# A change to a kernel

A Trainium2 kernel in raw Bass. Each change is traced through the code before it is run; then its result is given, and at the end why.

## The inputs

From the reference program:

~~~python
D_MODEL = 1024
BATCH = 1
SEQ = 256
DEPTH = 2
N_RET_HEADS = 4
RET_HEAD_DIM = 128
RET_WIDTH = N_RET_HEADS * RET_HEAD_DIM
POOL_WINDOWS = (2, 4, 8, 16)
POOL_GROUP_DIM = 128
POOL_WIDTH = len(POOL_WINDOWS) * POOL_GROUP_DIM
MIX_WIDTH = RET_WIDTH + POOL_WIDTH
IN_WIDTH = 4 * RET_WIDTH + POOL_WIDTH
CHUNK = 128
ROPE_BASE = 10000.0
CONV_WIDTH = 31
D_FF = -(-8 * D_MODEL // (3 * 256)) * 256
EPS = 1e-6
N_EVEN = (DEPTH + 1) // 2
N_ODD = DEPTH // 2
N_MIXERS = 2
CONV_WIDTH_2 = 3
HEAD_DIM = 64
N_Q_HEADS = D_MODEL // HEAD_DIM
N_KV_HEADS = 4
GROUP = N_Q_HEADS // N_KV_HEADS
WINDOW = 128
BLOCK = 128
D_FF_2 = ((8 * D_MODEL // 3 + 255) // 256) * 256
QKV_WIDTH = (N_Q_HEADS + 2 * N_KV_HEADS) * HEAD_DIM
N_CONV_LAYERS = (DEPTH + 1) // 2
N_ATTN_LAYERS = DEPTH // 2
_drawn_inputs = setup_inputs
def setup_inputs(seed=0):
    out = dict(first_inputs(seed))
    for name, value in second_inputs(seed + 1).items():
        if name != "x":
            out[name + "_2"] = value
    return out
def setup_inputs(seed=0):
    import zlib
    import numpy as np
    out = dict(_drawn_inputs(seed))
    spreads = {}
    factors = {'conv_b_pw1': 7.315,
     'conv_b_dw': 3.604,
     'conv_ln_b': 7.818,
     'conv_b_pw2': 4.713,
     'attn_q_gain_2': 5.508,
     'attn_k_gain_2': 7.588,
     'attn_sinks_2': 74.83}
    for name, (base, spread) in spreads.items():
        noise = np.random.default_rng([zlib.crc32(name.encode()), seed]).standard_normal(out[name].shape)
        drawn = base * np.exp(spread * noise) if base else spread * noise
        out[name] = __import__('jax').numpy.asarray(drawn.astype(out[name].dtype))
    for name, factor in factors.items():
        out[name] = (out[name] * factor).astype(out[name].dtype)
    return out
~~~

## The kernel

This version passes the check below. Parts that the changes do not touch are left out, as marked.

~~~python
from contextlib import ExitStack
import numpy as np
import concourse.bass as bass
from concourse import mybir
F32 = mybir.dt.float32
F32R = mybir.dt.float32r
I32 = mybir.dt.int32
ALU = mybir.AluOpType
ACT = mybir.ActivationFunctionType
AX = mybir.AxisListType
P = 128
D = 1024
T = 256
KD = D // P
FF = 2816
KF = FF // P
EPS = 1e-6
PIECE = 1024
CHUNK = 2 * PIECE
# ... lines 20 to 25 stand in the diff
N_CONF = 4
N_SHORT = 4
N_ATT = 6
COLS = {}
_at = 0
for _name, _n in (("mix_g", 16), ("inv", 1), ("sgn", 1), ("ffn_g", 16), ("fin_g", 8), ("ret_g", 4), ("pool_s", 4), ("b_pw1", 16),
                  ("w_dw", 256), ("b_dw", 8), ("ln_g", 8), ("ln_b", 8), ("b_pw2", 8), ("w_c3", 24),
                  ("mix2_g", 16), ("ffn2_g", 16), ("q_g", 1), ("k_g", 1)):
    COLS[_name] = _at
    _at += _n
NCOL = _at
FIRST_COLS = 18
C_ID, C_DEC, C_NEG, C_COR, C_MASK = 0, 128, 128 + 1024, 1536, 1600
NCONST = 1632
# ... lines 40 to 48 left out
G_QK, G_V, G_U, G_G, G_MO = 0, 64, 96, 128, 160
# ... lines 50 to 52 left out
TILES = 2944
# ... lines 54 to 56 left out
def _marks():
    at = set(range(7, TILES, 8))
    for g in G_FFN:
        at |= {g + UP_TILES + KF * (n + 1) - 1 for n in range(KD)}
    for g, n_outer in ((G_MO, N_RET), (G_PW2, N_CONF), (G_CO, N_SHORT), (G_WO, N_ATT)):
        at |= {g + 8 * n_outer + (8 - n_outer) * (j + 1) - 1 for j in range(KD)}
    return at
MARKS = _marks()
MARKED = list(np.cumsum([g in MARKS for g in range(TILES)]))
def upto(g):
    assert g in MARKS
    return int(MARKED[g])
# ... lines 69 to 91 left out
def x_done(i, k):
    return KD * i + k + 1
# ... lines 94 to 103 left out
def att_banks():
# ... lines 105 to 113 left out
    at = {key: free[n % 4] for n, key in enumerate(order)}
    before = {key: order[n - 4] if n >= 4 else None for n, key in enumerate(order)}
    return at, before
# ... lines 117 to 119 left out
        self.sem, self.n = sem, 0
# ... lines 121 to 124 left out
def model_kernel(nc, w, poolw, xT, pos, cols, rows, consts, shifts, out):
    ctx = ExitStack()
    with ctx:
        def sb(name, shape, dt=F32):
            return ctx.enter_context(nc.sbuf_tensor(name, shape, dt))
        def sem(name):
            return ctx.enter_context(nc.semaphore(name))
        raw_t = sb("raw_t", [P, RAW, CHUNK])
        hi_t = sb("hi_t", [P, RING, PIECE], F32R)
        lo_t = sb("lo_t", [P, RING, PIECE], F32R)
        h = sb("h", [P, KD, T])
        x2 = sb("x2", [P, KD, 2, T], F32R)
        f2 = sb("f2", [P, KF, 2, T], F32R)
        xh, xl, fh, fl = x2[:, :, 0, :], x2[:, :, 1, :], f2[:, :, 0, :], f2[:, :, 1, :]
        cst = sb("cst", [P, NCONST])
        col = sb("col", [P, NCOL])
        row = sb("row", [P, NROW])
        pw = sb("pw", [P, 4, P])
        one = sb("one", [P, P])
# ... lines 144 to 147 left out
        sq = sb("sq", [P, 2, T])
        dg4 = sb("dg", [P, 4, P])
        st = sb("st", [P, 6, 2])
        ssum2 = sb("ssum2", [P, T])
        gg = sb("gg", [P, KD])
# ... lines 153 to 162 stand in the diff
        s_dg, s_spread, s_rbc = sem("dg"), sem("spread"), sem("rbc")
        s_fh, s_fl = sem("fh"), sem("fl")
        dv, pl = Own(sem("dve_own")), Own(sem("pool_own"))
        def colv(name, i):
            return col[:, COLS[name] + i:COLS[name] + i + 1]
        def scratch(off, n):
            return scr[:, off:off + n]
        GAIN = {0: ("mix_g", 0), 1: ("ffn_g", 0), 2: ("mix_g", 8), 3: ("ffn_g", 8),
# ... lines 171 to 190 stand in the diff
                if 0 <= c - G_PW1 // 16 - 5 < KD:
                    send_unit(e, c - G_PW1 // 16 - 5)
                load_chunk(e, c)
            for n in range(KD):
                e.wait_ge(s_h, h_done(8, n))
                e.dma_start(out[:, n, :], h[:, n, :]).then_inc(s_out, 16)
            e.wait_ge(s_out, 16 * KD)
# ... lines 198 to 207 stand in the diff
                e.wait_ge(s_tiles, upto(8 * (p - RING) + 7))
            e.activation(hi_t[:, p % RING, :], raw_of(p), ACT.Copy).then_inc(s_hi, 1)
        def split_lo(e, p):
            if p >= RING:
                e.wait_ge(s_tiles, upto(8 * (p - RING) + 7))
# ... lines 213 to 219 stand in the diff
                hi_next[0] += 1
        def lo_to(e, c):
            while lo_next[0] < PIECES and 8 * (lo_next[0] - 3) + 3 <= c:
                split_lo(e, lo_next[0])
                lo_next[0] += 1
        def act_xh(e, i, k):
            if i:
                e.wait_ge(s_h, h_done(i, k))
            e.activation(xh[:, k, :], h[:, k, :], ACT.Copy, scale=gain(i, k)).then_inc(s_xh, 1)
        def dve_xl(e, i, k):
            e.wait_ge(s_xh, x_done(i, k))
            e.scalar_tensor_tensor(xl[:, k, :], h[:, k, :], gain(i, k), xh[:, k, :].bitcast(F32), ALU.mult,
                                   ALU.subtract).then_inc(s_xl, 1)
        def act_square(e, i, k):
            two = i == 4
            for n, (dst, by) in enumerate(((ssum, {}), (ssum2, {"scale": colv("fin_g", k)}))[:1 + two]):
                if k == 0:
                    if i and n == 0:
                        e.wait_ge(s_col_sums, i)
                    e.activation(dst[:, :], h[:, 0, :], ACT.Square, **by).then_inc(s_sq, 1)
                else:
                    add = ADD_AT[i] + (k - 1) * (1 + two) + n
                    if add >= 2:
                        e.wait_ge(s_ssum, add - 1)
                    e.activation(sq[:, add % 2, :], h[:, k, :], ACT.Square, **by).then_inc(s_sq, 1)
# ... lines 245 to 256 left out
        def piece(e, g):
            p, r = divmod(g, 8)
            return p % RING, r
        def tile(e, g, dst, k, parts, first, last, arrives=None):
            slot, r = piece(e, g)
            c = slice(r * P, (r + 1) * P)
            if r == 0:
                e.wait_ge(s_hi, g // 8 + 1)
            if arrives:
                e.wait_ge(*arrives[0])
            e.matmul(dst, hi_t[:, slot, c], parts[:, k, 0, :], start=first, stop=False, skip_group_check=True)
            if arrives:
                e.wait_ge(*arrives[1])
            e.matmul(dst, hi_t[:, slot, c], parts[:, k, 1, :], start=False, stop=False, skip_group_check=True)
            if r == 0:
                e.wait_ge(s_lo, g // 8 + 1)
            m = e.matmul(dst, lo_t[:, slot, c], parts[:, k, 0, :], start=False, stop=last, skip_group_check=True)
            if g in MARKS:
                m.then_inc(s_tiles, 1)
        def broad_run(e, g, to, ks, parts, last_k, arrives=None):
            n, at = len(to), g // 8 + 1
            if g % 8 == 0:
                e.wait_ge(s_hi, at)
            for j in range(n):
# ... lines 281 to 284 left out
                e.matmul(halves(banks[:, to[j], :]), hi_t[:, slot, r * P:(r + 1) * P], parts[:, ks[j], :, :],
                         start=ks[j] == 0, stop=False, skip_group_check=True)
            if g % 8 == 0:
                e.wait_ge(s_lo, at)
            for j in range(n):
                slot, r = piece(e, g + j)
                m = e.matmul(banks[:, to[j], 0:T], lo_t[:, slot, r * P:(r + 1) * P], parts[:, ks[j], 0, :],
                             start=False, stop=ks[j] == last_k, skip_group_check=True)
                assert j == n - 1 or g + j not in MARKS
            if g + n - 1 in MARKS:
                m.then_inc(s_tiles, 1)
        def strip(e, g, dsts, k, first, last, arrives=None):
            slot, r = piece(e, g)
            c = slice(r * P, (r + 4) * P)
            for i in range(2):
                t = slice(i * P, (i + 1) * P)
                if r == 0 and i == 0:
                    e.wait_ge(s_hi, g // 8 + 1)
                if arrives and i == 0:
                    e.wait_ge(*arrives[0])
                e.matmul(dsts[i], xh[:, k, t], hi_t[:, slot, c], start=first, stop=False, skip_group_check=True)
                if arrives and i == 0:
                    e.wait_ge(*arrives[1])
                e.matmul(dsts[i], xl[:, k, t], hi_t[:, slot, c], start=False, stop=False, skip_group_check=True)
                if r == 0 and i == 0:
                    e.wait_ge(s_lo, g // 8 + 1)
                m = e.matmul(dsts[i], xh[:, k, t], lo_t[:, slot, c], start=False, stop=last, skip_group_check=True)
            if g + 3 in MARKS:
                m.then_inc(s_tiles, 1)
        def x_of(i, k):
            return (s_xh, x_done(i, k)), (s_xl, x_done(i, k))
        def f_of(s, n):
            return (s_fh, f_done(s, n)), (s_fl, f_done(s, n))
        def plain(e, dst, lhs, rhs, start=True, stop=True):
            return e.matmul(dst, lhs, rhs, start=start, stop=stop, skip_group_check=True)
        def pe_col_sums(e, i):
            ps = banks[:, rms_bank(i), :]
            e.wait_ge(s_ssum, squares_in(i))
            for n, sums in enumerate((ssum, ssum2)[:2 if i == 4 else 1]):
                for a in range(2):
                    m = plain(e, ps[:, 2 * n + a:2 * n + a + 1], sums[:, a * P:(a + 1) * P], one[:, 0:1])
            m.then_inc(s_col_sums, 1)
        def dve_mean(e, i):
            e.wait_ge(s_col_sums, i + 1)
            m = e.tensor_scalar(st[:, 0, :], banks[:, rms_bank(i), 0:2], 1.0 / D, EPS, ALU.mult, ALU.add)
            if i == 4:
                m = e.tensor_scalar(st[:, 2, :], banks[:, rms_bank(i), 2:4], 1.0 / D, None, ALU.mult)
            m.then_inc(s_mean, 1)
        def pool_pow(e, i):
            e.wait_ge(s_mean, i + 1)
            e.tensor_tensor(st[:, 1, :], st[:, 0, :], mh[:, 0:2], ALU.pow).then_inc(s_pow, 1)
        def dve_dg(e, i):
            e.wait_ge(s_pow, i + 1)
            for n in range(4 if i == 4 else 2):
                src = st[:, 3 if i == 4 and n < 2 else 1, n % 2:n % 2 + 1]
                e.tensor_scalar(dg4[:, n, :], ident, src, None, ALU.mult).then_inc(s_dg, 1)
        def pe_spread(e, i):
            n = 4 if i == 4 else 2
            e.wait_ge(s_dg, DG_AT[i] + n)
            plain(e, banks[:, rms_bank(i), 0:n * P], one[:, :],
# ... lines 345 to 354 left out
        def pair_of(u, half):
            return banks[:, PAIRS[u % 3]:PAIRS[u % 3] + 2, half * T:(half + 1) * T]
        def pe_ffn(e, f):
            i, g0, s = 2 * f + 1, G_FFN[f], 2 * f + 1
            for k in range(KD):
                both = [PAIRS[v] + t for v in range(WIDE) for t in range(2)]
                broad_run(e, g0 + 4 * k, both, [k] * 4, x2, KD - 1, lambda k: x_of(i, k))
            for u in range(WIDE, KF):
                if u >= len(PAIRS):
                    e.wait_ge(s_up, KF * f + u - len(PAIRS) + 1)
                for t in range(2):
                    if u == 2 and t == 0:
                        pe_col_sums(e, i)
                    broad_run(e, g0 + 16 * u + 8 * t, [PAIRS[u % 3] + t] * KD, range(KD), x2, KD - 1)
# ... lines 369 to 380 left out
        def dve_ffn(e, f):
# ... lines 382 to 385 left out
            def low(u):
                e.wait_ge(s_fh, f_done(s, u))
                e.tensor_tensor(fl[:, u, :], m_ring[u % 2], fh[:, u, :].bitcast(F32), ALU.subtract).then_inc(s_fl, 1)
# ... lines 389 to 391 left out
            lo_to(e, g0 + 32)
# ... lines 393 to 396 left out
            lo_to(e, g0 + 48)
            dve_rbc(e, i)
            for u in range(KF):
                c = g0 + max(16 * (u + 1), 48)
                lo_to(e, c)
# ... lines 402 to 406 left out
                lo_to(e, c + 3)
                if u:
                    gate(u - 1)
                    lo_to(e, c + (11 if u > 1 else 3))
                    low(u - 1)
            gate(KF - 1)
            lo_to(e, g0 + UP_TILES + 19)
            low(KF - 1)
            for n in range(KD):
                c = g0 + UP_TILES + KF * (n + 1)
                lo_to(e, c)
                e.wait_ge(s_tiles, upto(c - 1))
# ... lines 419 to 422 left out
                if i + 1 < 8:
                    if n < KD - 1:
                        lo_to(e, c + 10)
                    dve_xl(e, i + 1, n)
                    if n < KD - 1:
                        lo_to(e, c + 18)
                    dve_square(e, i + 1, n)
        def act_ffn(e, f):
            i, g0, s = 2 * f + 1, G_FFN[f], 2 * f + 1
            def high(u):
                e.wait_ge(s_gated, KF * f + u + 1)
                e.activation(fh[:, u, :], m_ring[u % 2], ACT.Copy).then_inc(s_fh, 1)
            def side(u):
                e.wait_ge(s_tiles, upto(g0 + 16 * max(u, 1) + 15))
                if u >= 2:
                    e.wait_ge(s_up, KF * f + u - 1)
                e.activation(halves(b_ring[u % 2]), pair_of(u, 1), ACT.Copy).then_inc(s_side, 1)
            hi_to(e, g0 + 32)
            side(0)
            side(1)
            for u in range(KF):
                c = g0 + max(16 * (u + 1), 48)
                hi_to(e, c)
                if u >= WIDE:
                    side(u)
                hi_to(e, c + 3)
# ... lines 449 to 452 left out
                if u:
                    high(u - 1)
                    hi_to(e, c + (11 if u > 1 else 3))
            high(KF - 1)
            hi_to(e, g0 + UP_TILES + 19)
            for n in range(KD):
                c = g0 + UP_TILES + KF * (n + 1)
                hi_to(e, c)
                if i + 1 < 8:
                    act_xh(e, i + 1, n)
                    if n < KD - 1:
                        hi_to(e, c + 10)
                    act_square(e, i + 1, n)
# ... lines 466 to 473 left out
        def pe_out_blocks(e, s, g0, n_outer, order, first, last):
            for b in range(first, last):
# ... lines 476 to 480 left out
        def dve_out(e, s, g0, n_outer, bias=None):
            i = s + 1
            def parts(pair):
# ... lines 484 to 486 left out
            for pair in range(4):
                c = g0 + 8 * n_outer + (8 - n_outer) * (2 * pair + 2)
                lo_to(e, c)
                e.wait_ge(s_tiles, upto(c - 1))
# ... lines 491 to 498 left out
                if pair:
                    parts(pair - 1)
            parts(3)
        def act_out(e, s, g0, n_outer):
            i = s + 1
            for pair in range(4):
                c = g0 + 8 * n_outer + (8 - n_outer) * (2 * pair + 2)
                hi_to(e, c)
                for j in (2 * pair, 2 * pair + 1):
# ... lines 508 to 545 stand in the diff
            e.wait_ge(dv.sem, n)
            n = dv.mark(e.tensor_scalar(w1, w0, colv("inv", 0), None, ALU.mult))
            e.wait_ge(dv.sem, n)
# ... lines 549 to 556 stand in the diff
                n = dv.mark(e.scalar_tensor_tensor(w1, kk, -c, w1, ALU.mult, ALU.add))
            dve_square(e, 0, 4)
            e.wait_ge(dv.sem, n)
            n = dv.mark(e.tensor_scalar(kk, w1, HALF_PI, float(-TWO_PI), ALU.is_gt, ALU.mult))
            dve_square(e, 0, 5)
            e.wait_ge(dv.sem, n)
            n = dv.mark(e.scalar_tensor_tensor(w0, w1, HALF_PI, kk, ALU.add, ALU.add))
            dve_square(e, 0, 6)
            e.wait_ge(dv.sem, n)
# ... lines 566 to 575 stand in the diff
        vt = scratch(14 * T, 4 * T).rearrange("p (a b) -> p a b", a=2)
        gs = scratch(18 * T, 4 * T).rearrange("p (a b) -> p a b", a=4)
        up = scratch(22 * T, 4 * UPW).rearrange("p (a b) -> p a b", a=4)
        R0 = 22 * T + 4 * UPW
        ta = [scratch(R0 + n * 512, 512) for n in range(2)]
# ... lines 581 to 584 left out
        wide = [scratch(R1, UPW), scratch(R1 + UPW, UPW)]
        y_ap = [cos, sin, cosr, sinr]
        oT, o2 = qk[:, 0:4, :], qk[:, 4:8, :]
        gst = up[:, 0, 0:16]
        assert R1 + 4 * 384 <= SCR
        s_swap, s_qk, s_v, s_u, s_win, s_y = sem("swap"), sem("qk"), sem("v"), sem("u"), sem("win"), sem("y")
# ... lines 591 to 607 stand in the diff
                e.wait_ge(s_qk, u + 1)
                for t in range(2):
                    for k in range(KD):
                        tile(e, G_U + 16 * u + 8 * t + k, banks[:, u, t * T:(t + 1) * T], k, x2, k == 0, k == KD - 1)
            for u in range(2):
                e.wait_ge(s_qk, u + 3)
                for t in range(2):
                    for k in range(KD):
                        c = 16 * u + 8 * t + k
                        tile(e, G_G + c, banks[:, 2 + u, t * T:(t + 1) * T], k, x2, k == 0, k == KD - 1)
# ... lines 618 to 629 left out
            for half in range(2):
                ps = banks[:, 6 + half, :]
                e.wait_ge(s_pw, 16)
                e.wait_ge(s_y, 2 * half + 2)
                for a in range(2):
                    gi = 2 * half + a
# ... lines 636 to 639 left out
            for pr in range(2):
                e.wait_ge(s_oT, pr + 1)
                plain(e, banks[:, pr, :], one[:, :], oT[:, 2 * pr:2 * pr + 2, :]).then_inc(s_mu, 1)
                pe_out_blocks(e, 0, G_MO, N_RET, RET_ORDER, 4 + 8 * pr, 12 + 8 * pr)
            e.wait_ge(s_fl, f_done(0, 1))
            for hd in range(4):
                e.wait_ge(s_osq, hd // 2 + 1)
                for a in range(2):
                    m = plain(e, banks[:, 6, 2 * hd + a:2 * hd + a + 1], o2[:, hd, a * P:(a + 1) * P], one[:, 0:1])
# ... lines 649 to 651 left out
            for pr in range(2):
                e.wait_ge(s_d, pr + 1)
                plain(e, banks[:, pr, :], one[:, :], dgs[:, pr * 512:(pr + 1) * 512]).then_inc(s_gsp, 1)
            pe_out_blocks(e, 0, G_MO, N_RET, RET_ORDER, 32, 40)
            pe_out_rest(e, 0, G_MO, N_RET, RET_ORDER)
        def pe_head_scores(e, hd):
            ps = banks[:, 4 + hd, :]
            e.wait_ge(s_qk, 3 + hd // 2)
            if hd == 0:
                e.wait_ge(s_v, 2)
# ... lines 662 to 668 stand in the diff
            e.activation(cos, w0, ACT.Sin).then_inc(s_sines, 1)
# ... lines 670 to 676 stand in the diff
                e.activation(tb[u % 2][64:128], ps[0:64], ACT.Copy).then_inc(s_swap, 1)
            for u, c in zip(range(2), (156, 160)):
                hi_to(e, c)
                e.wait_ge(s_g, u + 1)
                e.activation(gs[:, 2 * u:2 * u + 2, :], halves(ta[u]), ACT.Silu).then_inc(s_gs, 1)
            for half in range(2):
                e.wait_ge(s_pp, half + 1)
                for a in range(2):
                    gi = 2 * half + a
                    e.activation(fh[:, 4 + gi, :], banks[:, 6 + half, a * T:(a + 1) * T], ACT.Copy,
                                 scale=colv("pool_s", gi)).then_inc(s_fh, 1)
            for pr in range(2):
                hi_to(e, G_MO + 4 + 8 * pr)
                e.wait_ge(s_d, pr + 1)
                e.activation(o2[:, 2 * pr:2 * pr + 2, :], oT[:, 2 * pr:2 * pr + 2, :], ACT.Square).then_inc(s_osq, 1)
            hi_to(e, G_MO + 32)
            for hd in range(4):
# ... lines 694 to 709 stand in the diff
                if u == 0:
                    e.wait_ge(dv.sem, tables)
                e.tensor_tensor(halves(ta[u % 2]), halves(ps), stretch(cosr, 1, 2), ALU.mult)
                n = dv.mark(e.tensor_tensor(halves(tb[u % 2]), halves(tb[u % 2]), stretch(sinr, 1, 2), ALU.mult))
                e.wait_ge(dv.sem, n)
                e.tensor_tensor(qk[:, 2 * u:2 * u + 2, :], halves(ta[u % 2]), halves(tb[u % 2]), ALU.add).then_inc(s_qk, 1)
            lo_to(e, 96)
            e.wait_ge(s_tiles, upto(G_V + 31))
            for a in range(2):
                e.tensor_scalar(vt[:, a, :], banks[:, 4 + a, :], st[:, 1, a:a + 1], None, ALU.mult).then_inc(s_v, 1)
            for u in range(2):
                c = G_U + 16 * (u + 1)
                lo_to(e, c)
                e.wait_ge(s_tiles, upto(c - 1))
# ... lines 724 to 726 left out
            for gi in range(4):
                e.wait_ge(s_win, gi + 1)
                e.scalar_tensor_tensor(y_ap[gi], wide[(0, 0, 1, 1)[gi]][:, 16:UPW], 1.0 / (2 << gi), up[:, gi, 16:UPW],
                                       ALU.mult, ALU.subtract).then_inc(s_y, 1)
            e.wait_ge(s_y, 4)
            for hd in range(4):
                lo_to(e, G_G + 4 + 8 * hd)
                e.wait_ge(s_scores, hd + 1)
                ps = banks[:, 4 + hd, :]
                dec = cst[:, C_DEC + T * hd:C_DEC + T * hd + T]
                e.tensor_tensor(sT[:, hd, 0:T], ps[:, 0:T], dec, ALU.mult)
                e.tensor_tensor(sT[:, hd, T:T + P], ps[:, T:T + P], dec[:, 0:P], ALU.mult).then_inc(s_sT, 1)
            for u, c in zip(range(2), (156, 160)):
                lo_to(e, c)
                e.wait_ge(s_tiles, upto(G_G + 16 * u + 15))
# ... lines 742 to 746 left out
            for half in range(2):
                e.wait_ge(s_fh, f_done(0, 2 * half + 1))
                for a in range(2):
                    gi = 2 * half + a
                    e.scalar_tensor_tensor(fl[:, 4 + gi, :], banks[:, 6 + half, a * T:(a + 1) * T], colv("pool_s", gi),
                                           fh[:, 4 + gi, :].bitcast(F32), ALU.mult, ALU.subtract).then_inc(s_fl, 1)
            for pr in range(2):
                lo_to(e, G_MO + 4 + 8 * pr)
# ... lines 755 to 757 left out
            lo_to(e, G_MO + 20)
            e.wait_ge(s_var, 1)
            e.tensor_scalar(gst[:, 0:8], banks[:, 6, 0:8], 1.0 / P, EPS, ALU.mult, ALU.add).then_inc(s_gmean, 1)
            lo_to(e, G_MO + 27)
# ... lines 762 to 765 left out
            lo_to(e, G_MO + 32)
            def low(hd):
                e.wait_ge(s_fh, f_done(0, 4 + hd))
                e.tensor_tensor(fl[:, hd, :], oT[:, hd, :], fh[:, hd, :].bitcast(F32), ALU.subtract).then_inc(s_fl, 1)
# ... lines 770 to 782 left out
        def pool_retention(e):
# ... lines 784 to 786 left out
            at = 0
            e.wait_ge(s_cst, 16)
            for gi in range(4):
                e.wait_ge(s_u, gi // 2 + 1)
                cur = up[:, gi, :]
                for s in range(gi + 1):
                    sh = 1 << s
                    low = 2 * sh - 1
                    dst = wide[at % 2]
                    if read[at % 2]:
                        e.wait_ge(s_y, read[at % 2])
                    e.wait_ge(pl.sem, pl.n)
                    pl.mark(e.tensor_tensor(dst[:, low:UPW], cur[:, low:UPW], cur[:, low - sh:UPW - sh], ALU.add))
                    read[at % 2] = 0
                    cur = dst
                    at += 1
                e.wait_ge(pl.sem, pl.n)
                e.tensor_tensor(cur[:, 16:32], cur[:, 16:32], cst[:, C_COR + 16 * gi:C_COR + 16 * gi + 16],
                                ALU.mult).then_inc(s_win, 1)
                read[(at - 1) % 2] = gi + 1
# ... lines 807 to 823 left out
        diags = [scratch(C4 + n * PIECE, PIECE).rearrange("p (a b c) -> p a b c", a=4, b=8) for n in range(NS)]
        assert C4 + NS * PIECE <= SCR
        cb = pw[:, :, :].rearrange("p a b -> p (a b)")
        shift, sum_d = ssum2[:, :], rb2[:, :]
        mask = cst[:, C_MASK:C_MASK + 32]
# ... lines 829 to 836 left out
        def c_pair(u, half):
            return banks[:, CPAIRS[u % 3]:CPAIRS[u % 3] + 2, half * T:(half + 1) * T]
# ... lines 839 to 856 left out
        def pe_conformer(e):
            for u in range(KD):
# ... lines 859 to 870 left out
                if u == 5:
                    e.wait_ge(s_dw, 2)
                    plain(e, banks[:, CONV_BANKS[1], 0:T], one[:, :], dw[:, 0, :], True, False)
                    plain(e, banks[:, CONV_BANKS[1], 0:T], one[:, :], dw[:, 1, :], False, True).then_inc(s_cpart, 1)
# ... lines 875 to 913 left out
        def act_conformer(e):
            def squares(first, n):
                if first == 0:
                    e.wait_ge(s_cen, 1)
                else:
                    e.wait_ge(s_dw, first + 1)
                if first >= NQ:
                    e.wait_ge(s_run, 2 * max(1, first - NQ))
                e.activation(dsq[:, first % NQ:first % NQ + n, :], dw[:, first:first + n, :], ACT.Square).then_inc(s_csq, 1)
            for u in range(KD):
                c = G_PW1 + 16 * (u + 1)
                hi_to(e, c)
                e.wait_ge(s_tiles, upto(c - 1))
                if u:
                    e.wait_ge(s_cup, u)
                e.activation(halves(cb), c_pair(u, 1), ACT.Copy).then_inc(s_cside, 1)
# ... lines 930 to 947 left out
            for j in range(KD):
# ... lines 949 to 956 left out
                e.activation(fh[:, j, :], dsq[:, j % NQ, :], ACT.Copy).then_inc(s_fh, 1)
        def dve_conformer(e):
# ... lines 959 to 981 left out
            def take(u):
# ... lines 983 to 986 left out
                else:
                    e.scalar_tensor_tensor(dw[:, u, :], ps, colv("b_dw", u), shift, ALU.add, ALU.subtract).then_inc(s_dw, 1)
            def gather(u, at, last=False):
                e.wait_ge(s_dw, u + 1)
                n = [e.tensor_tensor(sum_d, sum_d, dw[:, u, :], ALU.add)]
                e.wait_ge(s_csq, at)
# ... lines 993 to 1008 left out
            for u in range(2, KD):
# ... lines 1010 to 1022 left out
                if u == 5:
# ... lines 1024 to 1026 left out
                    e.tensor_tensor(dw[:, 0:2, :], dw[:, 0:2, :], stretch(shift, 1, 2), ALU.subtract).then_inc(s_cen, 1)
# ... lines 1028 to 1053 left out
            e.scalar_tensor_tensor(st[:, 0, :], st[:, 3, :], EPS, st[:, 4, :], ALU.add, ALU.subtract).then_inc(s_cmean, 1)
# ... lines 1055 to 1072 left out
        def low(e, j):
            e.wait_ge(s_fh, f_done(2, j))
            e.tensor_tensor(fl[:, j, :], dsq[:, j % NQ, :], fh[:, j, :].bitcast(F32), ALU.subtract).then_inc(s_fl, 1)
        def pool_conformer(e):
            e.wait_ge(s_fl, f_done(1, KF - 1))
            e.memset(scr[:, 0:NU * US_C], 0.0).then_inc(s_cpad, 1)
            pool_pow(e, 2)
            e.wait_ge(s_cmean, 1)
            e.tensor_tensor(st[:, 1, :], st[:, 0, :], mh[:, 0:2], ALU.pow).then_inc(s_cpow, 1)
# ... lines 1082 to 1109 left out
        def pe_short_spread(e):
            e.wait_ge(s_dg, DG_AT[4] + 4)
            plain(e, banks[:, RMS_BANK, :], one[:, :], dg4[:, :, :].rearrange("p a b -> p (a b)")).then_inc(s_spread, 1)
        def short_c(u):
            return G_CI + max(24 * (u // 2) + (16, 24)[u % 2], 48)
        def act_short(e):
            for u in range(16):
                j = u // 2
                hi_to(e, short_c(u))
                if u % 2 == 0:
# ... lines 1120 to 1122 left out
                    e.activation(sy_r[j % 2], su_r[j % 2][:, 6:6 + T], ACT.Copy, scale=colv("w_c3", j)).then_inc(s_stap, 1)
                else:
                    hi_to(e, short_c(u) + 3)
                    e.wait_ge(s_sgate, j + 1)
                    e.activation(fh[:, j, :], sc_r[j % 2], ACT.Copy).then_inc(s_fh, 1)
        def dve_short(e):
# ... lines 1129 to 1138 left out
            for u in range(16):
# ... lines 1140 to 1143 left out
                e.wait_ge(s_tiles, upto(G_CI + 24 * j + (15, 23)[u % 2]))
# ... lines 1145 to 1156 left out
                else:
# ... lines 1158 to 1164 left out
                    e.tensor_tensor(fl[:, j, :], sc_r[j % 2], fh[:, j, :].bitcast(F32), ALU.subtract).then_inc(s_fl, 1)
                    e.scalar_tensor_tensor(h[:, j, :], h[:, j, :], colv("fin_g", j), r1b, ALU.mult, ALU.mult).then_inc(s_res, 1)
            e.wait_ge(s_res, KD)
        def pool_short(e):
# ... lines 1169 to 1182 left out
            e.tensor_tensor(st[:, 1, :], st[:, 3, :], st[:, 5, :], ALU.mult).then_inc(s_pow, 1)
# ... lines 1184 to 1305 left out
        def act_q_copy(e, t, ps):
            e.wait_ge(s_tq, t + 1)
            e.activation(qT[:, 2 * t:2 * t + 2, :], halves(ps), ACT.Copy, scale=qg).then_inc(s_qT, 1)
        def act_exps(e, p):
            s, nm, den = sc[p % 3], small[p % 3][:, 0:4], small[p % 3][:, 4:8]
            e.wait_ge(s_nm, p + 1)
            for c in range(4):
                part, odd = c // 2, c % 2
# ... lines 1314 to 1316 left out
        def act_attention(e):
# ... lines 1318 to 1334 left out
            for half in range(2):
                e.wait_ge(s_tk, half + 1)
# ... lines 1337 to 1342 left out
            for p in range(8):
# ... lines 1344 to 1346 left out
                e.activation(pT[p % 2][:, 0, :], banks[:, ATT_BANK["w", p, 0], 0:384], ACT.Copy).then_inc(s_pTa, 1)
# ... lines 1348 to 1364 left out
        def dve_attention(e):
# ... lines 1366 to 1389 left out
            e.wait_ge(s_tiles, upto(G_KV + 31))
            for a, b in enumerate((6, 2)):
                e.tensor_scalar(kv[:, a, :], banks[:, b, :], st[:, 1, a:a + 1], None, ALU.mult).then_inc(s_kv, 1)
# ... lines 1393 to 1405 left out
            e.wait_ge(s_tiles, upto(G_Q1 + 31))
            q_scale(1)
            for p in range(8):
# ... lines 1409 to 1428 left out
                for odd in range(2):
                    r = slice(64 * odd, 64 * odd + 64)
                    m = e.tensor_tensor(halves(fl[r, p, :]), by_head[:, :, odd, :], halves(fh[r, p, :].bitcast(F32)),
                                        ALU.subtract)
# ... lines 1433 to 1452 left out
        def dve_divide(e, p):
# ... lines 1454 to 1457 left out
            for c in range(4):
                part, odd = c // 2, c % 2
                span = s[:, odd, 1:129] if part == 0 else s[:, odd, 129:385]
# ... lines 1461 to 1543 left out
def kernel(**inputs):
# ... lines 1545 to 1549 left out
    def tiles(w):
        k, n = w.shape
        return w.reshape(k // 128, 128, n // 128, 128).transpose(1, 2, 0, 3)
    def strips(w):
        k, n = w.shape
        return w.reshape(k // 128, 128, n // 512, 512).transpose(1, 2, 0, 3)
    def flat(t):
        return t.reshape(128, -1)
    def wide(t, n):
        return _np.concatenate([flat(t[:, 0:n].transpose(0, 2, 1, 3)), flat(t[:, n:])], axis=1)
    def outer(w, order, n):
        t = tiles(w)[:, :, list(order), :]
        return _np.concatenate([flat(t[:, :, 0:n].transpose(0, 2, 1, 3)), flat(t[:, :, n:])], axis=1)
    def mixed(*parts):
        t = _np.stack(parts, axis=2)
        return t.reshape(128, -1, *t.shape[3:])
    w_in = a["ret_w_in"][0]
    c_in = a["conv_w_in_2"][0]
    qkv = a["attn_w_qkv_2"][0]
    pw1 = a["conv_w_pw1"][0]
# ... lines 1570 to 1576 stand in the diff
    parts += ffn(a["ffn_w_gate"][1], a["ffn_w_up"][1], a["ffn_w_down"][1])
    parts += [flat(mixed(tiles(c_in[:, 0:1024]), tiles(c_in[:, 2048:3072]), tiles(c_in[:, 1024:2048]))),
              outer(a["conv_w_out_2"][0], range(8), N_SHORT)]
    parts += ffn(gu2[0][:, 0:2816], gu2[0][:, 2816:], a["ffn_w_down_2"][0])
    parts += [flat(strips(qkv[:, 0:512])), flat(strips(qkv[:, 1024:1536])), flat(strips(qkv[:, 512:1024])), outer(a["attn_w_o_2"][0], range(8), N_ATT)]
    parts += ffn(gu2[1][:, 0:2816], gu2[1][:, 2816:], a["ffn_w_down_2"][1])
    w = _np.concatenate(parts, axis=1)
    w = _np.ascontiguousarray(w.reshape(128, -1, CHUNK).transpose(1, 0, 2))
# ... lines 1585 to 1598 left out
    pos = _np.ascontiguousarray(_np.broadcast_to(a["positions"].reshape(1, 256), (128, 256)))
    xT = _np.ascontiguousarray(a["x"][0].T.reshape(8, 128, 256).transpose(1, 0, 2))
# ... lines 1601 to 1617 left out
    arrays = {"w": w, "poolw": poolw, "xT": xT, "pos": pos, "cols": cols, "rows": rows, "consts": c}
# ... lines 1619 to 1626 left out
~~~

## The check

Each version is built for the chip and then run in the instruction-level simulator with its race detector on. The run must end, and the outputs must be finite and agree with the reference within bounds. A version can fail by a data race, a semaphore race, a deadlock, NaN or inf, wrong values, a read of memory that it has not written, or a refusal by the build. The simulator fills memory that was never written with NaN and refuses most reads of bytes that still belong to an earlier tile. The race detector takes semaphore waits and drains, with what follows from them, as order. Queue order serves between TensorE's matmuls and transposes, except in the row-tile case below; on another engine it does not order a compute instruction's write after an earlier compute instruction's read, whatever the distance. It also counts as data races, when nothing orders them, two engines on one PSUM bank and 32-partition quadrant, reads included; two matmuls from different row tiles of one tiling mode into one bank and quadrant; and two Pool instructions in which different Q7 cores both read or both write the same 16 partitions, the cores being counted from each operand's start partition. A wait on an engine's compute instruction covers its earlier compute instructions. Most reads of SBUF or PSUM bytes last written under another tensor's name are refused, padding included.

## Change 1, to the kernel above

~~~diff
--- before.py
+++ after.py
@@ -20,6 +20,7 @@
 RAW = 3
 RING = 6
 SCR = 12288
+EARLY = 4
 WIDE = 2
 WARM_START = 14
 N_RET = 5
@@ -153,10 +154,11 @@
         scr = sb("scr", [P, SCR])
         banks = ctx.enter_context(nc.psum_tensor("banks", [P, 8, 512], F32))
         ident = cst[:, C_ID:C_ID + P]
-        s_first, s_raw = sem("first"), [sem(f"raw{i}") for i in range(RAW)]
-        s_x0, s_x1, s_cst, s_col0, s_col = sem("x0"), sem("x1"), sem("cst"), sem("col0"), sem("col")
+        s_first, s_raw = [sem(f"first{i}") for i in range(EARLY + 1)], [sem(f"raw{i}") for i in range(RAW)]
+        s_x, s_cst, s_col0, s_col = [sem(f"x{i}") for i in range(4)], sem("cst"), sem("col0"), sem("col")
         s_row, s_pw, s_pos, s_out = sem("row"), sem("pw"), sem("pos"), sem("out")
         s_hi, s_lo, s_tiles = sem("hi"), sem("lo"), sem("tiles")
+        s_hi_half, s_lo_half = sem("hi_half"), sem("lo_half")
         s_h, s_xh, s_xl, s_sq, s_ssum = sem("h"), sem("xh"), sem("xl"), sem("sq"), sem("ssum")
         s_one, s_mh, s_gg = sem("one"), sem("mh"), sem("gg")
         s_col_sums, s_mean, s_pow = sem("col_sums"), sem("mean"), sem("pow")
@@ -171,20 +173,24 @@
                 5: ("ffn2_g", 0), 6: ("mix2_g", 8), 7: ("ffn2_g", 8)}
         def gain(i, k):
             return gg[:, k:k + 1] if i == 4 else colv(GAIN[i][0], GAIN[i][1] + k)
+        cos, sin, w0, w1, kk = (scr[:, n * T:(n + 1) * T] for n in range(5))
+        posi = scr[:, 0:T].bitcast(I32)
         def load_chunk(e, c):
             if c >= RAW:
                 e.wait_ge(s_hi, 2 * (c - RAW) + 2)
                 e.wait_ge(s_lo, 2 * (c - RAW) + 2)
             e.dma_start(raw_t[:, c % RAW, :], w[c]).then_inc(s_raw[c % RAW], 16)
         def sync_program(e):
-            e.dma_start(h[:, 0:2, :], xT[:, 0:2, :]).then_inc(s_x0, 16)
-            e.dma_start(raw_t[:, 0, 0:PIECE], w[0, :, 0:PIECE]).then_inc(s_first, 16)
-            e.dma_start(h[:, 2:8, :], xT[:, 2:8, :]).then_inc(s_x1, 16)
-            e.dma_start(raw_t[:, 0, PIECE:CHUNK], w[0, :, PIECE:CHUNK]).then_inc(s_raw[0], 16)
+            e.dma_start(raw_t[:, 0, 0:512], w[0, :, 0:512]).then_inc(s_first[0], 16)
+            e.dma_start(raw_t[:, 0, 512:PIECE], w[0, :, 512:PIECE]).then_inc(s_first[1], 16)
+            for n in range(1, EARLY):
+                e.dma_start(h[:, 2 * n:2 * n + 2, :], xT[:, 2 * n:2 * n + 2, :]).then_inc(s_x[n], 16)
+                part = slice(n % 2 * PIECE, n % 2 * PIECE + PIECE)
+                e.dma_start(raw_t[:, n // 2, part], w[n // 2, :, part]).then_inc(s_first[n + 1], 16)
+            load_chunk(e, 2)
             e.dma_start(col[:, FIRST_COLS:NCOL], cols[:, FIRST_COLS:NCOL]).then_inc(s_col, 16)
-            load_chunk(e, 1)
+            e.dma_start(posi, pos).then_inc(s_pos, 16)
             e.dma_start(cst[:, :], consts).then_inc(s_cst, 16)
-            load_chunk(e, 2)
             e.dma_start(pw[:, :, :], poolw).then_inc(s_pw, 16)
             e.dma_start(row[:, :], rows).then_inc(s_row, 16)
             for c in range(RAW, w.shape[0]):
@@ -198,10 +204,20 @@
         def raw_of(p):
             return raw_t[:, p // 2 % RAW, (p % 2) * PIECE:(p % 2 + 1) * PIECE]
         def arrived(e, p):
-            if p == 0:
-                e.wait_ge(s_first, 16)
-            else:
-                e.wait_ge(s_raw[p // 2 % RAW], 16 * (p // 2 // RAW + 1))
+            chunk = p // 2
+            e.wait_ge(s_raw[chunk % RAW], 16 * (chunk // RAW + (1 if chunk % RAW >= EARLY // 2 else 0)))
+        def early_half(t, k):
+            return t[:, k // 2, (k % 2) * 512:(k % 2 + 1) * 512]
+        def early_raw(k):
+            c = k // 2 % 2 * PIECE + k % 2 * 512
+            return raw_t[:, k // 4, c:c + 512]
+        def early_hi(e, k):
+            e.wait_ge(s_first[max(k // 2 + 1, min(k, 1)) if k else 0], 16)
+            e.activation(early_half(hi_t, k), early_raw(k), ACT.Copy).then_inc(s_hi if k % 2 else s_hi_half, 1)
+        def early_lo(e, k):
+            e.wait_ge(s_hi if k % 2 else s_hi_half, k // 2 + 1)
+            e.tensor_tensor(early_half(lo_t, k), early_raw(k), early_half(hi_t, k).bitcast(F32),
+                            ALU.subtract).then_inc(s_lo if k % 2 else s_lo_half, 1)
         def split_hi(e, p):
             arrived(e, p)
             if p >= RING:
@@ -213,7 +229,7 @@
             e.wait_ge(s_hi, p + 1)
             e.tensor_tensor(lo_t[:, p % RING, :], raw_of(p), hi_t[:, p % RING, :].bitcast(F32),
                             ALU.subtract).then_inc(s_lo, 1)
-        hi_next, lo_next = [RING - 1], [RING - 1]
+        hi_next, lo_next = [RING], [EARLY + 1]
         def hi_to(e, c):
             while hi_next[0] < PIECES and 8 * (hi_next[0] - 4) + 3 <= c:
                 split_hi(e, hi_next[0])
@@ -508,38 +524,35 @@
                     act_xh(e, i, j)
                 for j in (2 * pair, 2 * pair + 1):
                     act_square(e, i, j)
-        cos, sin, w0, w1, kk = (scr[:, n * T:(n + 1) * T] for n in range(5))
-        posi = scr[:, 0:T].bitcast(I32)
         s_angle, s_sines = sem("angle"), sem("sines")
         def pe_start(e):
             e.wait_ge(s_one, 1)
             for _ in range(WARM_START):
                 plain(e, banks[:, RMS_BANK, 0:P], one[:, :], one[:, :])
         def act_start(e):
+            e.dma_start(h[:, 0:2, :], xT[:, 0:2, :]).then_inc(s_x[0], 16)
             e.dma_start(col[:, 0:FIRST_COLS], cols[:, 0:FIRST_COLS]).then_inc(s_col0, 16)
-            e.dma_start(posi, pos).then_inc(s_pos, 16)
+            e.wait_ge(s_one, 1)
+            e.activation(st[:, 5, 0:1], one[:, 0:1], ACT.Copy)
             for k in range(KD):
                 if k == 0:
-                    e.wait_ge(s_x0, 16)
                     e.wait_ge(s_col0, 16)
-                if k == 2:
-                    e.wait_ge(s_x1, 16)
+                if k % 2 == 0:
+                    e.wait_ge(s_x[k // 2], 16)
                 act_xh(e, 0, k)
-                if k in (1, 7):
-                    split_hi(e, k // 4)
-            for p in range(2, RING - 1):
-                if p == RING - 2:
-                    for k in range(KD):
-                        act_square(e, 0, k)
+                early_hi(e, k)
+            for p in range(EARLY, RING):
                 split_hi(e, p)
+            for k in range(KD):
+                act_square(e, 0, k)
             e.wait_ge(s_col, 16)
             e.wait_ge(s_gg, 1)
         def dve_start(e):
             e.memset(one[:, :], 1.0).then_inc(s_one, 1)
             for k in range(KD):
                 dve_xl(e, 0, k)
-                if k in (1, 7):
-                    split_lo(e, k // 4)
+                early_lo(e, k)
+            split_lo(e, EARLY)
             e.wait_ge(s_pos, 16)
             n = dv.mark(e.tensor_copy(w0, posi))
             e.wait_ge(s_col0, 16)
@@ -549,8 +562,10 @@
             n = dv.mark(e.tensor_scalar(kk, w1, float(1 / TWO_PI), MAGIC, ALU.mult, ALU.add))
             e.wait_ge(dv.sem, n)
             n = dv.mark(e.tensor_scalar(kk, kk, MAGIC, None, ALU.subtract))
-            split_lo(e, 2)
-            split_lo(e, 3)
+            e.wait_ge(s_col, 16)
+            e.tensor_tensor(gg[:, :], col[:, COLS["fin_g"]:COLS["fin_g"] + KD],
+                            col[:, COLS["mix2_g"]:COLS["mix2_g"] + KD], ALU.mult).then_inc(s_gg, 1)
+            lo_to(e, 19)
             for k, c in zip(range(4), (P1, P2, P3, P4)):
                 dve_square(e, 0, k)
                 e.wait_ge(dv.sem, n)
@@ -566,10 +581,6 @@
             e.tensor_scalar(w1, w1, PI_IN, -PI_IN, ALU.min, ALU.max).then_inc(s_angle, 1)
             dve_square(e, 0, 7)
             e.tensor_scalar(w0, w0, PI_IN, -PI_IN, ALU.min, ALU.max).then_inc(s_angle, 1)
-            split_lo(e, 4)
-            e.wait_ge(s_col, 16)
-            e.tensor_tensor(gg[:, :], col[:, COLS["fin_g"]:COLS["fin_g"] + KD],
-                            col[:, COLS["mix2_g"]:COLS["mix2_g"] + KD], ALU.mult).then_inc(s_gg, 1)
         UPW = 16 + T
         cosr, sinr = scratch(4 * T, T), scratch(5 * T, T)
         qk = scratch(6 * T, 8 * T).rearrange("p (a b) -> p a b", a=8)
@@ -591,17 +602,37 @@
         s_scores, s_sT, s_g, s_gs, s_pv, s_oT = sem("scores"), sem("sT"), sem("g"), sem("gs"), sem("pv"), sem("oT")
         s_pp, s_mu, s_d, s_osq, s_var = sem("pp"), sem("mu"), sem("d"), sem("osq"), sem("var")
         s_gmean, s_gpow, s_dgs, s_gsp, s_o = sem("gmean"), sem("gpow"), sem("dgs"), sem("gsp"), sem("o")
+        def pe_first_tiles(e, k):
+            half, at = k % 2, k // 2 + 1
+            dsts = [banks[:, v, t * T:(t + 1) * T] for v in range(2) for t in range(2)]
+            cols_of = [slice((4 * half + j) * P, (4 * half + j + 1) * P) for j in range(4)]
+            e.wait_ge(s_hi if half else s_hi_half, at)
+            e.wait_ge(s_xh, x_done(0, k))
+            for j in range(4):
+                e.matmul(dsts[j], hi_t[:, k // 2, cols_of[j]], x2[:, k, 0, :], start=k == 0 and j % 2 == 0, stop=False,
+                         skip_group_check=True)
+            e.wait_ge(s_xl, x_done(0, k))
+            for j in range(4):
+                e.matmul(dsts[j], hi_t[:, k // 2, cols_of[j]], x2[:, k, 1, :], start=False, stop=False,
+                         skip_group_check=True)
+            e.wait_ge(s_lo if half else s_lo_half, at)
+            for j in range(4):
+                m = e.matmul(dsts[j], lo_t[:, k // 2, cols_of[j]], x2[:, k, 0, :], start=False, stop=k == KD - 1,
+                             skip_group_check=True)
+            if half:
+                m.then_inc(s_tiles, 1)
         def pe_retention(e):
-            for u in range(4):
+            for k in range(KD):
+                pe_first_tiles(e, k)
+            for u in range(2, 4):
                 for t in range(2):
                     for k in range(KD):
                         c = 16 * u + 8 * t + k
-                        if c == 34:
+                        if c == 48:
                             pe_col_sums(e, 0)
-                        if c == 46:
+                        if c == 60:
                             pe_spread(e, 0)
-                        tile(e, G_QK + c, banks[:, u, t * T:(t + 1) * T], k, x2, k == 0, k == KD - 1,
-                             x_of(0, k) if c < KD else None)
+                        tile(e, G_QK + c, banks[:, u, t * T:(t + 1) * T], k, x2, k == 0, k == KD - 1)
             for k in range(KD):
                 strip(e, G_V + 4 * k, (banks[:, 4, :], banks[:, 5, :]), k, k == 0, k == KD - 1)
             for u in range(2):
@@ -662,7 +693,6 @@
             plain(e, ps[:, 0:T], qk[:, 4 + hd, 0:P], qk[:, hd, :])
             plain(e, ps[:, T:T + P], qk[:, 4 + hd, P:T], qk[:, hd, P:T]).then_inc(s_scores, 1)
         def act_retention(e):
-            hi_to(e, 27)
             hi_to(e, 35)
             e.wait_ge(s_angle, 2)
             e.activation(sin, w1, ACT.Sin, scale=colv("sgn", 0))
@@ -670,7 +700,7 @@
             for u, c in zip(range(4), (51, 59, 67, 75)):
                 hi_to(e, c)
                 ps = banks[:, u, :]
-                e.wait_ge(s_tiles, upto(16 * u + 15))
+                e.wait_ge(s_tiles, upto(16 * max(u, 1) + 15))
                 if u >= 2:
                     e.wait_ge(s_qk, u - 1)
                 e.activation(tb[u % 2][0:64], ps[64:128], ACT.Copy)
@@ -694,16 +724,16 @@
                 e.wait_ge(s_o, hd + 1)
                 e.activation(fh[:, hd, :], oT[:, hd, :], ACT.Copy).then_inc(s_fh, 1)
         def dve_retention(e):
-            lo_to(e, 34)
+            lo_to(e, 48)
             dve_mean(e, 0)
             e.wait_ge(s_cst, 16)
             dve_dg(e, 0)
-            lo_to(e, 46)
+            lo_to(e, 60)
             dve_rbc(e, 0)
             e.wait_ge(s_sines, 1)
             e.tensor_tensor(cosr, cos, rbc[:, :], ALU.mult)
             tables = dv.mark(e.tensor_tensor(sinr, sin, rbc[:, :], ALU.mult))
-            for u, c in zip(range(4), (51, 59, 67, 75)):
+            for u, c in zip(range(4), (63, 67, 71, 75)):
                 lo_to(e, c)
                 ps = banks[:, u, :]
                 e.wait_ge(s_swap, u + 1)
@@ -1570,7 +1600,7 @@
     gu2 = a["ffn_w_gate_up_2"]
     def ffn(gate, up, down):
         return [wide(mixed(tiles(gate), tiles(up)), 2 * WIDE), flat(tiles(down))]
-    parts = [flat(tiles(w_in[:, 0:1024])), flat(strips(w_in[:, 1024:1536])), flat(tiles(w_in[:, 2048:2560])),
+    parts = [wide(tiles(w_in[:, 0:1024]), 4), flat(strips(w_in[:, 1024:1536])), flat(tiles(w_in[:, 2048:2560])),
              flat(tiles(w_in[:, 1536:2048])), outer(a["mix_w_out"][0], (4, 5, 6, 7, 0, 1, 2, 3), N_RET)]
     parts += ffn(a["ffn_w_gate"][0], a["ffn_w_up"][0], a["ffn_w_down"][0])
     parts += [flat(mixed(tiles(pw1[:, 0:1024]), tiles(pw1[:, 1024:2048]))), outer(a["conv_w_pw2"][0], range(8), N_CONF)]
~~~

### Trace

1. The hunks in order.
- `EARLY = 4` is new.
- Semaphores: `s_first` becomes 5, `s_x0/s_x1` become `s_x[0..3]`, and `s_hi_half`, `s_lo_half` are new.
- `cos..kk`, `posi` move up. `sync_program` loads pieces 0 to 3 of `raw_t` in parts, `h` in pairs, then chunk 2, `col`, `posi`, `cst`.
- `arrived` changes its count; `early_half/raw/hi/lo` split half pieces.
- `hi_next` starts at 6, `lo_next` at 5.
- `act_start`, `dve_start`: new split order, a one-column write of `st[:, 5]`, `gg` earlier.
- `pe_first_tiles` interleaves k over banks 0 and 1; column sums move to c = 48 and the spread to c = 60.
- `act_retention` waits `max(u, 1)`; `dve_retention` gets new `lo_to` points.
- Host: the first 1024 columns of `w_in` are packed by `wide(..., 4)`.

2. Early loads. `s_first[0]` covers w[0] columns 0:512 and `s_first[1]` covers 512:1024. For n=1 the part is 1024:2048 of chunk 0 on `s_first[2]`; n=2 is 0:1024 of chunk 1 on `s_first[3]`; n=3 is 1024:2048 of chunk 1 on `s_first[4]`. Each DMA has its own semaphore. `early_hi` indexes `max(k // 2 + 1, min(k, 1)) if k else 0`: k=0 gives 0, k=1 gives 1, k=2,3 give 2, k=4,5 give 3, k=6,7 give 4. `early_raw`: k=1 is chunk 0 at 512, k=2 chunk 0 at 1024, k=4 chunk 1 at 0, k=7 chunk 1 at 1536. All agree.

3. Does `arrived` miscount for later chunks? Chunks 0 and 1 no longer raise `s_raw`. Chunk 2: 2 >= 2, so 16*(0+1)=16. Chunk 3: `s_raw[0]` >= 16*(1+0)=16, its first increment. Chunk 4: `s_raw[1]` >= 16. Chunk 5: `s_raw[2]` >= 32, its second. Right. Full multiples of 16 are awaited, which the Trainium skill (DMA: Bandwidth & Descriptors) requires before data counts as landed.

4. Split counts. Odd k raises `s_hi`, so pieces 0 to 3 give 1 to 4; even k raises `s_hi_half` to 1 to 4. `split_hi(4)`, `split_hi(5)` give 5 and 6, and `hi_next` is 6. On DVE `early_lo` gives `s_lo` 4, `split_lo(EARLY)` gives 5, `lo_next` 5. `early_lo` waits `k // 2 + 1` on the matching semaphore. `load_chunk(3)` waits `s_hi`, `s_lo` >= 2, which are k=3's increments and cover k=0..2 on the same engines. Raw slot 0 is safe to overwrite. Chunk 4 waits 4 and 4, chunk 5 waits 6 and 6.

5. x loads. `act_xh(e, 0, k)` follows `s_x[k // 2]` at even k, and `s_col0` once. `s_x[0]` is raised by the ACT-issued DMA, 1 to 3 by SP. The reads of `h` and `col` in `dve_xl` follow `s_xh`, after ACT's own waits. `posi` is now loaded by SP; DVE waits `s_pos`. `cos` shares those bytes, but ACT writes it only after `s_angle` 2, behind DVE's read; same tensor `scr`.

6. The added activation on `st[:, 5, 0:1]` reads `one` after `s_one`. It is ahead of every `s_xh`, so any later writer of `st[:, 5]` behind the ACT chain is ordered. No printed reader consumes that value before a later stage. Both operands are SBUF fp32: legal.

7. Data layout. `tiles` gives [p, n, k, 128]; `wide(t, 4)` puts [p, k, 4, 128] first, so tile k*4+j. Piece k//2 holds k even at tiles 0..3 and k odd at 4..7, matching `cols_of`. j = 2v+t matches `dsts`. The rest is n = 4..7 by k, offset 32 + 8(n-4) + k, which is `16 * u + 8 * t + k` for u = 2, 3.

8. PSUM flags: does `start=k == 0 and j % 2 == 0` lose a group? At k=0, j=0 starts bank 0 and clears the whole 2 KiB bank's bits, then sets columns 0:256. j=1 has no start and finds its bits clear, so it overwrites. No later matmul there starts. The Trainium skill on PSUM gives exactly this idiom for two groups on disjoint columns of one bank. j=2 and j=3 do the same in bank 1. Had both started, the second would have cleared the first; they do not.

9. PE waits. k even: `s_hi_half` >= k//2+1 and `s_lo_half` likewise; k odd: `s_hi`, `s_lo`. `s_xh`, `s_xl` >= k+1. `s_tiles` rises at k = 1, 3, 5, 7, four times, equal to marks 7, 15, 23, 31, each after that piece's last use. Thus `split_hi(6)` waiting for 1 may reuse slot 0.

10. ACT reads of banks 0 and 1: both groups finish only at k=7, so u=0 needs `upto(31)`=4; `16 * max(u, 1) + 15` gives 31, 31, 47, 63. Had it remained 15, that wait alone would not cover k=7. DVE reads bank u after `s_swap` u+1, so ACT and DVE are apart. PE rewrites banks 0, 1 after `s_qk` u+1.

11. Deadlock at start. DVE `lo_to(e, 19)` takes l=5 (8*2+3=19), needing `s_hi` 6. ACT makes 5 and 6 before its squares, waiting only on `s_raw[2]`. ACT's squares wait on DVE's adds, which follow `lo_to(19)`. No cycle. `gg` waits `s_col`, an unblocked SP DMA; ACT's `s_gg` wait is at its end.

12. Deadlock in the middle. PE c=32..47 uses pieces 4, 5: `s_lo` 6 is reached. c=48 waits for the squares; DVE completes them in `dve_start`. DVE `lo_to(48)` takes 6, 7, 8 (8*5+3=43), needing `s_tiles` up to 3 and `s_hi` 9, which ACT's `hi_to(35)` supplies. Then mean and dg. PE c=48..59 uses pieces 6, 7, present before `dve_mean`. PE c=60 waits for dg; DVE then does `lo_to(60)`, pieces 9 and 10, needing `s_tiles` 5 and `s_hi` 11. ACT's `hi_to(51)` makes 9, 10 after `s_angle`; chunk 5 needs only counts 6. No cycle.

13. Deadlock at the end of the block. ACT u=1 makes hi 11 with `s_tiles` 6. DVE u=1 `lo_to(67)` makes lo 11, before `s_swap` 2 is needed. ACT u=2 makes hi 12 (`s_tiles` 7), waits `s_qk` 1, which DVE gives at u=0. DVE u=3 `lo_to(75)` makes lo 12. ACT u=3 hi 13 needs `s_tiles` 8, reached at c=63. PE strips 64..95 need pieces 8 to 11, all made without waiting on a strip. Progress continues; `lo_to(96)` takes 13 and 14.

14. The RMS bank. Column sums at c=48 and the spread at c=60 are on `rms_bank(0)`, whose value is left out. The spread is now closer to the strips on banks 4, 5, but in the old code too nothing printed ordered the `dve_rbc` read before those strips, so the bank's choice must already keep them apart. The first scores, on banks from 4 up, wait `s_qk` 3, after `dve_rbc`. Banks 2 and 3 hold the open tiles; `RMS_BANK` serves other phases and its definition is unseen.

15. Semaphores grow by 8 (4+2+2). The full total is not printed, and the Trainium skill gives 256. SBUF does not grow.

16. Weighing: counts, layout, flags and wait chains agree. The riskiest new access is ACT reading bank 0 while PE interleaves into it, closed by `upto(16 * max(u, 1) + 15)`; next is the shared-bank start flag, closed by `j % 2 == 0`. What remains uncertain is only in left-out lines. The forecast is a pass.

Verdict before the run: it passes the check (chance of passing: 88 in 100).

### Result

The version passed the check. It also gave the right result on a Trainium2 chip.

## Why change 1 passed

A near version deadlocked:

~~~text
DeadlockException: Deadlock detected!
simulate(): machine quiescent with 44 timeline(s) still parked — deadlock:
  core 0 I-3217: parked on SemWait { wait: SyncWait { sync_type: semaphore, id: 119, ant_name: Some("hi"), wait_mode: sem_ge_imm, wait_value: Some(7), wait_reg: None }, receive_overhead_ns: 7 }
  core 0 I-6392: parked on SemWait { wait: SyncWait { sync_type: semaphore, id: 128, ant_name: Some("ssum"), wait_mode: sem_ge_imm, wait_value: Some(7), wait_reg: None }, receive_overhead_ns: 29 }
~~~

From that version to this one:

~~~diff
--- before.py
+++ after.py
@@ -563,4 +563,7 @@
             e.wait_ge(dv.sem, n)
             n = dv.mark(e.tensor_scalar(kk, kk, MAGIC, None, ALU.subtract))
+            e.wait_ge(s_col, 16)
+            e.tensor_tensor(gg[:, :], col[:, COLS["fin_g"]:COLS["fin_g"] + KD],
+                            col[:, COLS["mix2_g"]:COLS["mix2_g"] + KD], ALU.mult).then_inc(s_gg, 1)
             lo_to(e, 19)
             for k, c in zip(range(4), (P1, P2, P3, P4)):
@@ -568,5 +571,4 @@
                 e.wait_ge(dv.sem, n)
                 n = dv.mark(e.scalar_tensor_tensor(w1, kk, -c, w1, ALU.mult, ALU.add))
-            lo_to(e, 27)
             dve_square(e, 0, 4)
             e.wait_ge(dv.sem, n)
@@ -580,8 +582,4 @@
             dve_square(e, 0, 7)
             e.tensor_scalar(w0, w0, PI_IN, -PI_IN, ALU.min, ALU.max).then_inc(s_angle, 1)
-            lo_to(e, 35)
-            e.wait_ge(s_col, 16)
-            e.tensor_tensor(gg[:, :], col[:, COLS["fin_g"]:COLS["fin_g"] + KD],
-                            col[:, COLS["mix2_g"]:COLS["mix2_g"] + KD], ALU.mult).then_inc(s_gg, 1)
         UPW = 16 + T
         cosr, sinr = scratch(4 * T, T), scratch(5 * T, T)
~~~

The weak place is the start-up handshake between VectorE and ScalarE. `act_start` runs all its `act_square` calls, then waits `s_gg`; only afterwards does `act_retention` reach `hi_to(e, 35)`, which splits pieces 6 to 8. So nothing in `dve_start` may need `s_hi` above 6 before `gg` and those of its squares that ScalarE's own squares wait for (up to k = 5) are done. Here `lo_to(e, 19)` takes piece 5 alone (8·2+3 = 19) and needs `s_hi` 6, given before the squares. `gg` is raised ahead of it, and pieces 6 to 8 wait for `lo_to(e, 48)`.

The near version had `lo_to(e, 27)` before `dve_square(e, 0, 4)`. That takes piece 6 (8·3+3 = 27) and waits `hi` >= 7, the first parked line. ScalarE's k = 6 square has add 5 and waits `s_ssum` 4, which VectorE never gives, so it never splits piece 6. The line parked on `ssum` >= 7 is likely TensorE in `pe_col_sums`. The cycle itself comes from the code; the message confirms the `hi` wait.

`lo_to(e, 35)` before `gg` would have closed a second cycle: without the `lo_to(e, 27)` it takes pieces 6 and 7 and waits `s_hi` 7 first, while ScalarE waits `s_gg` (not run alone).

Bank sharing is sound too: `start=k == 0 and j % 2 == 0` starts each bank once, on disjoint columns, as the skill page on PSUM allows.

The trace in hindsight. Step 11 decided it: `lo_to(e, 19)` needs only `s_hi` 6, made before the squares, and `gg` precedes it. Step 12 places pieces 6 to 8 after `dve_start`. Recounted: 43 and `s_tiles` 3 for piece 8, 59 and `s_tiles` 5 for piece 10. Step 16 ranked the bank 0 read and the start flag as riskiest, whereas the near version broke in the chain of step 11. Step 14 rested on the left-out `rms_bank` and step 15 on an unprinted semaphore total; the passing run settles both for the check, and the separate chip run gave the right result.

To carry over. When weight splits are moved between start-up work on two engines, compute the highest piece each `lo_to` takes and check that the other engine raises that `s_hi` count before any wait on results this engine gives only later.
